# A change to a kernel

A Trainium2 kernel in raw Bass. Each change is traced through the code before it is run; then its result is given, and at the end why.

## The inputs

From the reference program:

~~~python
D_MODEL = 1024
BATCH = 1
SEQ = 256
DEPTH = 1
M_HEADS = 4
M_HEAD_DIM = D_MODEL // (2 * M_HEADS)
M_CHUNK = 64
CONV_W = 4
A_HEADS = 8
A_KV_GROUPS = 2
A_HPG = A_HEADS // A_KV_GROUPS
A_HEAD_DIM = D_MODEL // (2 * A_HEADS)
CMP_BLOCK = 32
CMP_STRIDE = 16
SEL_BLOCK = 64
SEL_TOP_N = 16
WINDOW = 512
Q_BLOCK = 128
FORCED_BONUS = 1e3
NUM_BUCKETS = 32
MAX_DISTANCE = 128
N_EXPERTS = 32
TOP_K = 4
D_EXPERT = D_MODEL
SWIGLU_LIMIT = 7.0
SWIGLU_ALPHA = 1.702
EXPERT_ROWS = 128
EPS = 1e-6
D_MIX = M_HEADS * M_HEAD_DIM + A_HEADS * A_HEAD_DIM
SPLIT_SIZES = (
    M_HEADS * M_HEAD_DIM,
    M_HEADS * M_HEAD_DIM,
    M_HEADS * M_HEAD_DIM,
    M_HEADS * M_HEAD_DIM,
    M_HEADS,
    M_HEADS,
    A_HEADS * A_HEAD_DIM,
    A_KV_GROUPS * A_HEAD_DIM,
    A_KV_GROUPS * A_HEAD_DIM,
    A_KV_GROUPS * A_HEAD_DIM,
    A_KV_GROUPS * A_HEAD_DIM,
    A_KV_GROUPS * A_HEAD_DIM,
    A_KV_GROUPS * A_HEAD_DIM,
    A_HEADS * 3,
)
D_IN = sum(SPLIT_SIZES)
DEPTH_2 = 2
def setup_inputs(seed=0):
    out = dict(first_inputs(seed))
    for name, value in second_inputs(seed + 1).items():
        if name != "x":
            out[name + "_2"] = value
    return out
def setup_inputs(seed=0):
    import zlib
    import numpy as np
    out = dict(_drawn_inputs(seed))
    spreads = {}
    factors = {'g_post_ffn': 3.16,
     'pos_cmp_k': 8.0,
     'b_router': 3.717,
     'b_up': 8.0,
     'b_down': 8.0,
     'q_norm_g_2': 8.0,
     'k_norm_g_2': 7.055,
     'lambda_q1_2': 3.279,
     'subln_g_2': 4.251,
     'b_rg_2': 8.0,
     'b_ig_2': 8.0,
     'rec_norm_g_2': 3.858,
     'norm_ffn_g_2': 3.72}
    for name, (base, spread) in spreads.items():
        noise = np.random.default_rng([zlib.crc32(name.encode()), seed]).standard_normal(out[name].shape)
        drawn = base * np.exp(spread * noise) if base else spread * noise
        out[name] = __import__('jax').numpy.asarray(drawn.astype(out[name].dtype))
    for name, factor in factors.items():
        out[name] = (out[name] * factor).astype(out[name].dtype)
    return out
~~~

## The kernel

This version passes the check below. Parts that the changes do not touch are left out, as marked.

~~~python
import math
from contextlib import ExitStack
import numpy as np
import concourse.bass as bass
from concourse import mybir
F32 = mybir.dt.float32
I32 = mybir.dt.int32
ALU = mybir.AluOpType
ACT = mybir.ActivationFunctionType
AX_X = mybir.AxisListType.X
P = 128
D = 1024
CHUNKS = D // P
S = 256
TT = S // P
META = 16
T2 = META + S
# ... lines 18 to 33 left out
L2 = 2
H2, HD2 = 4, 64
ROPE = 16
REC = 512
FF = 2816
NF = FF // P
# ... lines 40 to 49 left out
    at, out = 0, {}
# ... lines 51 to 56 left out
    half = BUCKETS // 2
# ... lines 58 to 62 left out
    at, width = const_at()
# ... lines 64 to 103 left out
    out, at = {}, 0
# ... lines 105 to 108 left out
def spread(ap, n):
    return ap.unsqueeze(1).broadcast_to([ap.shape[0], n, ap.shape[1]])
# ... lines 111 to 142 left out
p_turned pt_ready pv_made ya_ready y_made y_out sq_y_ready y_summed x1_ready
var_ready y_var n2_var n2_sq n2_summed h2_turned h2_rows routed logits_ready logit_exp_in logit_exp gates_ready
# ... lines 145 to 147 left out
AGAIN = {
    "m_sq": ("params_turned", 1), "m_summed": ("params_ready", 1), "m_root": ("x_turned", 1), "m_y": ("trel_made", 1),
    "m_x": ("residual_ready", 1), "n_sq": ("trel_copied", 1), "n_summed": ("cmp_bias_made", 1),
    "n_root": ("cmp_bias_ready", 1), "n_h": ("bias_turned", 1), "xr_made": ("z_made", 15), "xr_out": ("z_out", 15),
    "gt_made": ("bias_ready", 1), "gt_out": ("sq_ready", 1), "rows_made": ("norm_summed", 1), "rows_sq": ("var_ready", 1),
    "rows_summed": ("rstd_ready", 1), "rows_root": ("c_sig", 1), "rows_free": ("c_silu", 1), "roped": ("ada_made", 1),
    "rows_turned": ("ada_rest_made", 1), "qk_in": ("mod_ready", 1), "xc_ready": ("h_ready", 8),
    "gates_made": ("h2_ready", 8), "gates_sig": ("scored", 8), "lru_exp": ("max_ready", 8), "mult_in": ("prob_ready", 8),
    "mult_out": ("prob_scaled", 8), "gelu_in": ("p_turned", 8), "gelu_sig": ("pt_ready", 8), "rec_sq": ("pv_made", 8),
    "rec_mean": ("conv_ready", 4), "rec_root": ("conv_sig", 4), "rec_ready": ("qk_ready", 4), "v_made": ("kcv_ready", 1),
    "v_out": ("cmp_made", 1), "scored2": ("cmp_out", 1), "max2": ("gate_abs", 1), "prob2": ("rows_ready", 1),
    "mixed2": ("a_turned", 1), "turned2": ("a_ready", 1), "at2": ("gate_log", 1), "o2_made": ("rows_spread", 4),
    "tail_scored": ("decay_in", 4), "tail_max": ("decay_ready", 4), "tail_prob": ("decay_masked", 4),
    "tail_mixed": ("floor_ready", 4), "tail_turned": ("qk_made", 4), "tail_t": ("w_ready", 4), "o2_tail": ("num_made", 4),
# ... lines 162 to 168 stand in the diff
          w_cmp_k, w_cmp_v, pos_cmp_k, pos_cmp_v, rel_bias, w_out, w_router, b_router, w_up, b_up,
          w_down, b_down, meta_tokens_2, norm_mix_g_2, w_in_2, q_norm_g_2, k_norm_g_2, lambda_q1_2,
          lambda_k1_2, lambda_q2_2, lambda_k2_2, subln_g_2, conv_w_2, conv_b_2, w_rg_2, b_rg_2,
          w_ig_2, b_ig_2, lru_L_2, rec_norm_g_2, w_out_2, norm_ffn_g_2, w_gu_2, w_down_2,
# ... lines 173 to 175 left out
    r2, n2 = rows_at(ROWS2, n1)
# ... lines 177 to 179 left out
    with ExitStack() as ctx:
# ... lines 181 to 184 left out
        pb = [ctx.enter_context(nc.psum_tensor(f"bank{i}", [P, 512], F32)) for i in range(8)]
# ... lines 186 to 188 left out
        PC = sb("param_cols", [P, n_cols])
        xT = sb("xT", [P, CHUNKS, T2])
        ones = sb("ones", [P, P])
        eps = sb("eps", [P, 1])
        mean_d = sb("mean_d", [P, P])
        hT = sb("hT", [P, CHUNKS, T2])
        sq = sb("sq", [P, CHUNKS, T2])
        yT = sb("yT", [P, CHUNKS, T2])
        rstd = sb("rstd", [P, T2])
        mod = sb("modulation", [P, 48])
        gt1 = sb("gt1", [P, CHUNKS])
        gt2 = sb("gt2", [P, CHUNKS])
# ... lines 201 to 209 left out
        xv = xT[:, :, 0:S]
        hv, sqv, yv = hT[:, :, 0:S], sq[:, :, 0:S], yT[:, :, 0:S]
# ... lines 212 to 231 left out
        ZC = in_spare(8 * (3 + S)).rearrange("p (k n) -> p k n", k=8)
# ... lines 233 to 247 left out
        GA = b1("branch_gates", [P, TT, 24])
# ... lines 249 to 275 left out
        two = ExitStack()
# ... lines 277 to 320 left out
        def sync_block1(sp):
# ... lines 322 to 330 left out
            for name, src in rows.items():
                a = r1[name]
                sp.dma_start(PR1[a:a + ROWS1[name], :], src).then_inc(s["params_in"], 16)
            for a, src in ((0, pos_cmp_k), (CMP_BLOCK, pos_cmp_v)):
                for half in (0, AD):
                    sp.dma_start(POSR[a:a + CMP_BLOCK, half:half + AD], src[0]).then_inc(s["params_in"], 16)
# ... lines 337 to 343 left out
        def scalar_loads(act):
# ... lines 345 to 352 left out
            for name, src in rows.items():
                a = r2[name] - n1
                act.dma_start(PR2[a:a + ROWS2[name], :], src).then_inc(s["params2_in"], 16)
            act.dma_start(wr[:], w_router[0].rearrange("(k p) n -> p k n", p=P)).then_inc(s["small_in"], 16)
            act.dma_start(brr[:], b_router).then_inc(s["small_in"], 16)
            for i, (dst, src) in enumerate(((LQ, lambda_q1_2), (LK, lambda_k1_2), (LQ, lambda_q2_2), (LK, lambda_k2_2))):
                act.dma_start(dst[2 * (i // 2):2 * (i // 2) + 2, :], src).then_inc(s["small_in"], 16)
        def gpsimd_block1(pool):
# ... lines 361 to 365 left out
            pool.memset(eps[:], EPS).then_inc(s["const_ready"], 1)
# ... lines 367 to 369 left out
            for h in range(MH):
                pool.wait_ge(s["decay_ready"], h + 1)
                blocks = DE[:, h % 2, 0:384].rearrange("p (b j) -> p b j", b=3)[:, 0:3:2, :]
                pool.tensor_tensor(blocks, blocks, spread(C["causal"], 2), ALU.mult).then_inc(s["decay_masked"], 1)
        def scalar_block1(act):
            st = Steps(act, s["steps_a"])
            def root(summed, bank, done):
                act.wait_ge(s[summed], 1)
                act.activation(rstd[:, 0:S], bank[:, 0:S], ACT.Sqrt, bias=eps[:]).then_inc(s[done], 1)
            act.wait_ge(s["c_turned"], 1)
            act.activation(sc[:], pb[4][:, 448:448 + CHUNKS], ACT.Sigmoid).then_inc(s["c_sig"], 1)
# ... lines 381 to 390 left out
            act.activation(TR, pb[5][0:AH, 0:384], ACT.Copy).then_inc(s["trel_copied"], 1)
# ... lines 392 to 396 left out
            for dst, src in ((WCK, w_cmp_k), (WCV, w_cmp_v)):
                act.dma_start(dst, src[0].rearrange("(m odd) d e -> (odd d) m e", odd=2)).then_inc(s["cmp_w_in"], 16)
# ... lines 399 to 404 left out
            def pair(u):
# ... lines 406 to 411 left out
            act.activation(GA[:], pb[1][:, 0:48].rearrange("p (t n) -> p t n", t=2), ACT.Sigmoid).then_inc(s["z_out"], 1)
            def conv_sigmoid(j):
# ... lines 414 to 416 left out
                act.activation(SG[:, j % 2, :, :], CV[:, 2 * j:2 * j + 2, :], ACT.Sigmoid).then_inc(s["conv_sig"], 1)
            for j in range(4):
# ... lines 419 to 421 left out
                act.activation(ZC[:, 2 * j:2 * j + 2, 3:3 + S], pair(2 + j), ACT.Copy).then_inc(s["z_out"], 1)
            z_wait(6)
            act.activation(KCV[:], pair(6), ACT.Copy).then_inc(s["z_out"], 1)
            conv_sigmoid(0)
            z_wait(7)
            act.activation(QT[:, 0:2, :], pair(7), ACT.Copy, scale=AD ** -0.5).then_inc(s["z_out"], 1)
            z_wait(8)
            act.activation(QT[:, 2:4, :], pair(8), ACT.Copy, scale=AD ** -0.5).then_inc(s["z_out"], 1)
# ... lines 430 to 445 left out
            for j in range(2):
                z_wait(11 + j)
                act.activation(VM[:, :, 256 * j:256 * j + 256], pair(11 + j), ACT.Copy).then_inc(s["z_out"], 1)
            conv_sigmoid(3)
            for j in range(2):
                z_wait(13 + j)
                act.activation(SO[:, 2 * j:2 * j + 2, :], pair(13 + j), ACT.Sigmoid).then_inc(s["z_out"], 1)
# ... lines 453 to 455 left out
            for h in range(MH):
                act.wait_ge(s["decay_in"], h + 1)
                act.activation(DE[:, h % 2, :], DE[:, h % 2, :], ACT.Exp, scale=-1.0).then_inc(s["decay_ready"], 1)
                act.activation(EN[:, h % 2, :], pb[h][:, S:2 * S], ACT.Exp, scale=-1.0).then_inc(s["floor_ready"], 1)
# ... lines 460 to 481 left out
            def heads_out(c):
                act.wait_ge(s["pv_made"], 2 * c + 2)
                act.activation(yv[:, 4 + c, :], pb[4 + c % 2][:, 0:S], ACT.Copy).then_inc(s["ya_ready"], 1)
# ... lines 485 to 495 left out
            for j in range(4):
                act.wait_ge(s["y_made"], j + 1)
                act.activation(hv[:, 2 * j:2 * j + 2, :], pb[j][:].rearrange("p (k n) -> p k n", k=2), ACT.Copy).then_inc(s["y_out"], 1)
            root("y_summed", pb[4], "y_var")
            root("n2_summed", pb[5], "n2_var")
            for b in range(4):
                act.wait_ge(s["h2_turned"], b + 1)
                act.activation(h2[:, b // 2, 512 * (b % 2):512 * (b % 2) + 512], pb[b][:], ACT.Copy).then_inc(s["h2_rows"], 1)
# ... lines 504 to 510 left out
            act.activation(gtT[:], pb[5][0:E, 0:S], ACT.Copy).then_inc(s["gates_t"], 1)
        def vector_block1(dve):
            st = Steps(dve, s["steps_v"])
            tt, ts, stt = dve.tensor_tensor, dve.tensor_scalar, dve.scalar_tensor_tensor
# ... lines 515 to 521 left out
            tt(sqv, xv, xv, ALU.mult).then_inc(s["sq_ready"], 1)
            dve.wait_ge(s["var_ready"], 1)
            dve.reciprocal(rstd[:, 0:S], rstd[:, 0:S]).then_inc(s["rstd_ready"], 1)
# ... lines 525 to 527 left out
            dve.tensor_copy(PC[:, pos_at:n_cols], pb[4][:, n1:n1 + 64]).then_inc(s["params_ready"], 1)
# ... lines 529 to 540 left out
            for k in range(CHUNKS):
                ts(hv[:, k, :], sqv[:, k, :], A1[:, k:k + 1], mod[:, k:k + 1], ALU.mult, ALU.add).then_inc(s["h_ready"], 1)
            def conv(j):
                dve.wait_ge(s["z_out"], 3 + j)
                cw = lambda w, ch: PC[:, r1["conv_qk"] + 8 * w + ch:r1["conv_qk"] + 8 * w + ch + 1]
                for w in (3, 2, 1, 0):
                    for ch in (2 * j, 2 * j + 1):
                        src = ZC[:, ch, w:w + S]
# ... lines 549 to 605 left out
            stt(A2[:], mod[:, 32:40], 1.0, pc("g_pre_ffn", CHUNKS), ALU.add, ALU.mult).then_inc(s["mod_ready"], 1)
# ... lines 607 to 620 left out
            def head_out(h):
# ... lines 622 to 629 left out
                tt(yv[:, h, :], bank[:, 0:S], dd, ALU.mult).then_inc(s["ym_ready"], 1)
# ... lines 631 to 651 left out
            for par in range(2):
                gate = GA[:].rearrange("p q (hh par b) -> p par q hh b", par=2, b=3)[:, par, :, :, 0]
# ... lines 654 to 686 left out
            for j in range(4):
                dve.wait_ge(s["y_out"], j + 1)
                part = hv[:, 2 * j:2 * j + 2, :]
                tt(sqv[:, 2 * j:2 * j + 2, :], part, part, ALU.mult).then_inc(s["sq_y_ready"], 1)
            def square(k):
                dve.wait_ge(s["x1_ready"], k + 1)
                tt(sqv[:, k, :], xv[:, k, :], xv[:, k, :], ALU.mult).then_inc(s["n2_sq"], 1)
            dve.wait_ge(s["y_var"], 1)
            st(dve.reciprocal(rstd[:, 0:S], rstd[:, 0:S]))
            st(tt(sqv, hv, spread(rstd[:, 0:S], CHUNKS), ALU.mult))
            for k in range(CHUNKS):
                stt(xv[:, k, :], sqv[:, k, :], gt1[:, k:k + 1], xv[:, k, :], ALU.mult, ALU.add).then_inc(s["x1_ready"], 1)
# ... lines 699 to 701 left out
            dve.wait_ge(s["n2_var"], 1)
            st(dve.reciprocal(rstd[:, 0:S], rstd[:, 0:S]))
            st(tt(sqv, xv, spread(rstd[:, 0:S], CHUNKS), ALU.mult))
            for k in range(CHUNKS):
                ts(hv[:, k, :], sqv[:, k, :], A2[:, k:k + 1], mod[:, 24 + k:25 + k], ALU.mult, ALU.add).then_inc(s["h2_ready"], 1)
# ... lines 707 to 737 left out
            stt(lru_c[:, 0, :], lru, -1.0, lru, ALU.mult, ALU.min).then_inc(s["lam_in"], 1)
# ... lines 739 to 777 left out
        def tensor_block1(pe):
# ... lines 779 to 1047 left out
            mm(pb[4][:, 0:2], lam_sum[:, 1:2].broadcast_to([4, P]), C["pair"][0:4, :], start=True, stop=True).then_inc(s["lam_made"], 1)
# ... lines 1049 to 1068 left out
        def sync_experts(sp):
            for j in FIRST:
# ... lines 1071 to 1075 left out
                dst, src = expert_slab(0, j)
                sp.dma_start(dst, src).then_inc(slot_in[j], 16)
            sp.wait_ge(s["table_ready"], 1)
            with sp.Fori(1, E) as e:
                before = sp.value_load(table[0:1, 2, bass.ds(e - 1, 1)], min_val=1, max_val=ITEMS)
                for j in range(EXPERT_SLABS):
                    sp.wait_ge(expert_used, EXPERT_SLABS * before + (j + 1))
                    dst, src = expert_slab(e, j)
                    sp.dma_start(dst, src).then_inc(slot_in[j], 16)
# ... lines 1085 to 1162 left out
        def scalar_pass(act, q, count):
            def rows_in(i):
                act.wait_ge(q["gathered"], i + 1)
                act.activation(xrow[:], bankG[:], ACT.Copy).then_inc(q["x_copied"], 1)
# ... lines 1167 to 1172 left out
            with act.Fori(0, count) as i:
                act.wait_ge(q["u_free"], i + 2)
                act.activation(sg[:], gl[:], ACT.Sigmoid, scale=ALPHA).then_inc(q["sig_ready"], 1)
# ... lines 1176 to 1179 left out
                act.activation(pgt[:], bankG[:, 0:S], ACT.Copy).then_inc(q["pg_rows"], 1)
                act.wait_ge(expert_used, EXPERT_SLABS * i + 2 * EXPERT_SLABS)
                act.activation(ye[:], bankY[:], ACT.Copy).then_inc(q["y_rows"], 1)
# ... lines 1183 to 1186 left out
        def vector_pass(dve, q, count):
            ts = dve.tensor_scalar
# ... lines 1189 to 1194 left out
            def one_hot(e):
                dve.tensor_copy(hot[:], cst[0:2 * E, bass.ds(cat["twice"][0] + e, 1)].broadcast_to([2 * E, CAP])).then_inc(q["hot_ready"], 1)
# ... lines 1197 to 1202 left out
            with dve.Fori(0, count) as i:
# ... lines 1204 to 1214 left out
                ts(ln[:], bankU1[:], LIMIT, -LIMIT, ALU.min, ALU.max).then_inc(q["u_free"], 1)
# ... lines 1216 to 1232 left out
        PB = b3("probs2", [P, 2, 2, 416])
# ... lines 1234 to 1236 left out
        WG = b3("w_gates2", [P, 2, 4, HD2])
# ... lines 1238 to 1243 left out
        FA = b3("ffn_act", [P, NF, T2])
        three.close()
        QT2, KT2 = QK[:, 0:4, :], QK[:, 4:8, :]
        FS = PB[:].rearrange("p a c n -> p (a c n)")[:, 0:4 * T2].rearrange("p (k n) -> p k n", k=4)
        flat_fa = FA[:].rearrange("p k n -> p (k n)")
        XR = flat_fa[:, 0:4 * (T2 + 3)].rearrange("p (k n) -> p k n", k=4)
        FSv = flat_fa[:, 0:4 * T2].rearrange("p (k n) -> p k n", k=4)
        part = lambda i: flat_fa[:, 1100 + 4 * T2 * i:1100 + 4 * T2 * (i + 1)].rearrange("p (k n) -> p k n", k=4)
        XC, GT, RG, IG = (part(i) for i in range(4))
        INNER = sq[:, 0:4, :]
        WORK = QK[:, 0:4, :]
        flat_sq, flat_y, flat_h = (v[:].rearrange("p k n -> p (k n)") for v in (sq, yT, hT))
# ... lines 1256 to 1270 left out
        RT = in_dead(128).rearrange("p (g d) -> p g d", g=8)
        TA = in_dead(5 * HD2).rearrange("p (j d) -> p j d", j=5)
        TB = in_dead(5 * ROPE).rearrange("p (j d) -> p j d", j=5)
        GTL = in_dead(L2 * HD2).rearrange("p (l d) -> p l d", l=L2)
# ... lines 1275 to 1281 stand in the diff
            old = AGAIN[name]
            return t2[name], (old[1] if old else 0) + n
        COLUMNS2 = [1536, 1792, 2048, 2304, 512, 768, 0, 256, 1024, 1280]
        def layer_slab(l, i):
# ... lines 1286 to 1294 left out
        def slab_done(l, i):
            if i < 2:
                return at("xr_made", 4 * l + 2 * i + 2)
            if i < 4:
                return at("gt_made", 4 * l + 2 * (i - 2) + 2)
# ... lines 1300 to 1307 left out
            return at("down_made", 8 * l + (i - 36) // 2 + 1)
        def o_rows(l, t):
            return 3 * l + t + 1
        def sync_block2(sp):
            last = EXPERT_SLABS * passes(sp)
            for n in range(L2 * LAYER_SLABS):
# ... lines 1314 to 1318 left out
                k, w, src = layer_slab(l, i)
                sp.dma_start(slab(n % SLOTS, k, w), src.rearrange("(k p) n -> p k n", p=P)).then_inc(slot_in[n % SLOTS], 16)
# ... lines 1321 to 1323 left out
                a = slice(512 * half, 512 * half + 512)
                sp.dma_start(rows_of[:, :, a], outb[:, :, a]).then_inc(t2["stored"], 16)
            sp.wait_ge(t2["stored"], 32)
# ... lines 1327 to 1333 stand in the diff
                pe.wait_ge(*at(sem, count))
# ... lines 1335 to 1342 stand in the diff
                pe.wait_ge(slot_in[slot], 16 * (before + 4 * l + i // SLOTS + 1))
                return slab(slot, 8, 256) if i < 36 else slab(slot, 11, P)
            for l in range(L2):
                n = NEEDED[l]
                def chunk(bank, w, m, src, columns, made=None):
                    for k in range(CHUNKS):
                        if made:
                            pe.wait_ge(*at(made, 8 * l + k + 1))
                        ins = mm(bank[:, 0:columns], w[:, k, P * m:P * m + P], src[:, k, 0:columns], start=(k == 0), stop=(k == CHUNKS - 1))
                    return ins
                def row_tile(bank, a, w, t):
# ... lines 1354 to 1365 stand in the diff
                    if c == 3:
                        pe.wait_ge(*at("gates_sig", 4 * l + 1))
                    for half in range(2):
                        for r in range(2):
                            q = slice(HD2 * half, HD2 * half + HD2)
                            ins = mm(pb[a + r][q, 0:T2], WG[q, r, c, :], XC[q, c, :], start=True, stop=True)
                    ins.then_inc(t2["gates_made"], 1)
                w_k, w_q = [], []
                w_k.append(slab_in(l, 4))
                pe.wait_ge(*at("xr_out", 4 * l + 2))
                for t in range(2):
                    row_tile(t, 0, w_k[0], t)
                pe.wait_ge(t2["gate_w_in"], 64 * (l + 1))
                pe.wait_ge(*at("xr_out", 4 * l + 4))
                pe.wait_ge(*at("gt_out", 4 * l + 4))
                for c in range(3):
                    lru_gates(c)
                w_k.append(slab_in(l, 5))
# ... lines 1384 to 1514 left out
                for m in range(4, CHUNKS):
                    if m % 2 == 0:
                        w_o.append(slab_in(l, 10 + m // 2))
                    if m == 7:
                        pe.wait_ge(*at("out2_added", 8 * l + 1))
                    rec_half(m, w_o[m // 2])
                    att_half(m, w_o[m // 2])
                    mean_part(3, m - 4, n, "f_sq", 8 * l + m - 3, "f_summed")
# ... lines 1523 to 1534 stand in the diff
                    for t in range(TT):
                        for i in range(4):
                            ins = tp(pb[4 + 2 * half + t][:, P * i:P * i + P], xT[:, 4 * half + i, P * t:P * t + P], ident)
                        ins.then_inc(t2["x_out"], 1)
                pe.wait_ge(*at("gu_out", 11 * l + 10))
                for m in range(CHUNKS):
                    for half in range(2):
                        w = slab_in(l, 36 + 2 * m + half)
                        for k in range(11):
# ... lines 1544 to 1587 stand in the diff
                    act.activation(RG[:, c, :], pb[a][:, 0:T2], ACT.Sigmoid, bias=PC[:, r2["b_rg_2"] + 4 * l + c:r2["b_rg_2"] + 4 * l + c + 1])
                    act.activation(IG[:, c, :], pb[a + 1][:, 0:T2], ACT.Sigmoid, bias=PC[:, r2["b_ig_2"] + 4 * l + c:r2["b_ig_2"] + 4 * l + c + 1])\
                       .then_inc(t2["gates_sig"], 1)
                def row_bank(j):
                    return pb[(0, 1, 4, 5, 0)[j]][:, 0:512 if j < 4 else 256]
                def row_squares(j):
# ... lines 1594 to 1597 left out
                    act.activation(SQR[:, j % 2, 0:bank.shape[1]], bank, ACT.Square).then_inc(t2["rows_sq"], 1)
                def row_root(j):
                    act.wait_ge(*at("rows_summed", 5 * l + j + 1))
                    g = 8 if j < 4 else 4
                    root(SS[:, j, 0:g], SS[:, j, 0:g], 1.0 / HD2).then_inc(t2["rows_root"], 1)
# ... lines 1603 to 1617 left out
                act.activation(INNER[:, :, 0:n], INNER[:, :, 0:n], ACT.Sigmoid, scale=2.0 * math.sqrt(2.0 / math.pi)).then_inc(t2["gelu_sig"], 1)
# ... lines 1619 to 1628 left out
                act.activation(FSv, FSv, ACT.Sqrt).then_inc(t2["mult_out"], 1)
# ... lines 1630 to 1640 left out
                def values_in(t):
                    act.wait_ge(*at("v_made", 3 * l + t + 1))
                    if t < 2:
                        act.activation(V2[:, t, :], pb[(7, 2)[t]][:], ACT.Copy).then_inc(t2["v_out"], 1)
# ... lines 1645 to 1657 left out
                def turned_in(h):
# ... lines 1659 to 1662 left out
                    act.activation(ATM[:, h % 2, :], pb[1][0:48, 384:512], ACT.Copy).then_inc(t2["at2"], 1)
# ... lines 1664 to 1677 left out
                root(rstd[:, 0:n], pb[0][:, 0:n], 1.0 / REC).then_inc(t2["rec_root"], 1)
# ... lines 1679 to 1681 left out
                if l == 0:
                    act.wait_ge(*at("tail_turned", 1))
                    act.activation(ATT[:], pb[3][0:META, 256:384], ACT.Copy).then_inc(t2["tail_t"], 1)
# ... lines 1685 to 1692 left out
                if l == 0:
                    act.wait_ge(*at("o2_tail", 1))
                    for h in range(H2):
                        ins = act.activation(OQT[:, P * h:P * h + P], pb[3][0:META, P * h:P * h + P], ACT.Square, accum_out=SOUT[0:META, 2, h:h + 1])
                st(out_squares(3))
                tiles = [SOUT[:, 0:2, :]] + ([SOUT[0:META, 2, :]] if l == 0 else [])
# ... lines 1699 to 1715 stand in the diff
                act.activation(outb[:, t, 512 * half:512 * half + 512], pb[4 + b][:], ACT.Copy).then_inc(t2["rows_out"], 1)
# ... lines 1717 to 1747 stand in the diff
                for j, scale, g in ((0, 1.0, GQ[:, 1, l, :]), (2, HD2 ** -0.5, GQ[:, 0, l, :])):
                    stt(TA[:, j:j + 2, :], cos[:, 0:2, :], scale, spread(g, 2), ALU.mult, ALU.mult)
                    stt(TB[:, j:j + 2, low], sin[:, 0:2, low], scale, spread(g[:, high], 2), ALU.mult, ALU.mult)
                    stt(TB[:, j:j + 2, high], sin[:, 0:2, high], scale, spread(g[:, low], 2), ALU.mult, ALU.mult)
# ... lines 1752 to 1757 stand in the diff
                        for c in (2 * pair, 2 * pair + 1):
                            src, cw = XR[:, c, w:w + T2], col("conv_w_2", 16 * l + 4 * w + c)
                            if w == 3:
                                ins = ts(XC[:, c, :], src, cw, col("conv_b_2", 4 * l + c), ALU.mult, ALU.add)
                            else:
                                ins = stt(XC[:, c, :], src, cw, XC[:, c, :], ALU.mult, ALU.add)
# ... lines 1764 to 1769 stand in the diff
                st(ts(inner, inner, 0.044715, 1.0, ALU.mult, ALU.add))
                tt(inner, inner, g, ALU.mult).then_inc(t2["gelu_in"], 1)
                def row_sums(j):
                    dve.wait_ge(*at("rows_sq", 5 * l + j + 1))
                    g = 8 if j < 4 else 4
                    dve.tensor_reduce(SS[:, j, 0:g], SQR[:, j % 2, 0:HD2 * g].rearrange("p (g d) -> p g d", g=g), AX_X, ALU.add)\
                       .then_inc(t2["rows_summed"], 1)
                def row_rope(j):
                    g = 8 if j < 4 else 4
                    bank = pb[(0, 1, 4, 5, 0)[j]][:, 0:HD2 * g].rearrange("p (g d) -> p g d", g=g)
                    rows = (QN[:, j, :] if j < 4 else TN).rearrange("p (g d) -> p g d", g=g)
                    dve.wait_ge(*at("rows_root", 5 * l + j + 1))
                    st(dve.reciprocal(SS[:, j, 0:g], SS[:, j, 0:g]))
                    tt(rows, bank, spread_last(SS[:, j, 0:g], HD2), ALU.mult).then_inc(t2["rows_free"], 1)
                    dve.wait_ge(*at("rows_free", 5 * l + j + 1))
                    tt(RT[:, 0:g, low], rows[:, :, high], spread(TB[:, j, low], g), ALU.mult)
                    st(tt(RT[:, 0:g, high], rows[:, :, low], spread(TB[:, j, high], g), ALU.mult))
                    st(tt(rows, rows, spread(TA[:, j, :], g), ALU.mult))
# ... lines 1788 to 1794 left out
                stt(FSv, WORK, 1.0, FSv, ALU.add, ALU.mult).then_inc(t2["mult_in"], 1)
# ... lines 1796 to 1815 left out
                tt(sq[:, 4:8, 0:n], rec, rec, ALU.mult).then_inc(t2["rec_sq"], 1)
# ... lines 1817 to 1826 left out
                def mix(h):
# ... lines 1828 to 1836 left out
                    stt(PM[:, h % 2, 32:32 + META], q[:, 400:416], sums[:, 3:4], p[:, 400:416], ALU.mult, ALU.add).then_inc(t2["mixed2"], 1)
# ... lines 1838 to 1844 left out
                if l == 0:
# ... lines 1846 to 1849 left out
                    stt(PL[:, 2, :], PL[:, 1, :], SMT[:, 1:2], PL[:, 0, :], ALU.mult, ALU.add).then_inc(t2["tail_mixed"], 1)
# ... lines 1851 to 1864 left out
                if l == 0:
                    st(ins)
                    ins = dve.reciprocal(SOUT[0:META, 2, :], SOUT[0:META, 2, :])
# ... lines 1868 to 1872 left out
                for t in tiles:
                    m = P if t < 2 else META
                    dve.wait_ge(*at("o2_turned", o_rows(l, t)))
                    src = pb[(1, 7, 3)[t]][:, 0:H2 * m].rearrange("p (h r) -> p h r", h=H2)
                    ts(yT[:, 0:4, P * t:P * t + m], src, gains[:, l:l + 1], None, ALU.mult).then_inc(t2["att_ready"], 1)
                for m in range(CHUNKS):
                    dve.wait_ge(*at("out2_made", 8 * l + m + 1))
                    x = xT[:, m, 0:n]
                    tt(x, pb[OUT2_BANKS[m]][:, 0:n], x, ALU.add).then_inc(t2["out2_added"], 1)
                    dve.wait_ge(*at("out2_added", 8 * l + m + 1))
                    tt(sq[:, m, 0:n], x, x, ALU.mult).then_inc(t2["f_sq"], 1)
# ... lines 1884 to 1892 stand in the diff
                        ins = tt(gs, pb[4 * (j % 2) + m][:, 0:n], gs, ALU.mult)
                    st(ins)
                    for m in range(2):
                        ins = tt(FA[:, 2 * j + m, 0:n], pb[4 * (j % 2) + 2 + m][:, 0:n], FS[:, 2 * (j % 2) + m, 0:n], ALU.mult)
                    ins.then_inc(t2["gu_out"], 1)
# ... lines 1898 to 1904 stand in the diff
        block = ctx.enter_context(nc.Block())
        @block.sync
        def _(sp):
            sync_block1(sp)
            sync_experts(sp)
            sync_block2(sp)
# ... lines 1911 to 1916 stand in the diff
            scalar_block1(act)
            scalar_experts(act)
            scalar_block2(act)
# ... lines 1920 to 1929 left out
_INS = ['x', 'c', 'w_ada', 'b_ada', 'g_pre_mix', 'g_post_mix', 'g_pre_ffn', 'g_post_ffn', 'w_in', 'b_gates', 'conv_qk',
        'w_cmp_k', 'w_cmp_v', 'pos_cmp_k', 'pos_cmp_v', 'rel_bias', 'w_out', 'w_router', 'b_router', 'w_up', 'b_up',
        'w_down', 'b_down', 'meta_tokens_2', 'norm_mix_g_2', 'w_in_2', 'q_norm_g_2', 'k_norm_g_2', 'lambda_q1_2',
        'lambda_k1_2', 'lambda_q2_2', 'lambda_k2_2', 'subln_g_2', 'conv_w_2', 'conv_b_2', 'w_rg_2', 'b_rg_2',
        'w_ig_2', 'b_ig_2', 'lru_L_2', 'rec_norm_g_2', 'w_out_2', 'norm_ffn_g_2', 'w_gu_2', 'w_down_2']
# ... lines 1935 to 1953 left out
~~~

## The check

Each version is built for the chip and then run in the instruction-level simulator with its race detector on. The run must end, and the outputs must be finite and agree with the reference within bounds. A version can fail by a data race, a semaphore race, a deadlock, NaN or inf, wrong values, a read of memory that it has not written, or a refusal by the build. The simulator fills memory that was never written with NaN and refuses most reads of bytes that still belong to an earlier tile.

## Change 1, to the kernel above

~~~diff
--- before.py
+++ after.py
@@ -162,7 +162,7 @@
     "o2_root": ("ym_ready", 4), "o2_rows": ("cmp_scored", 1), "o2_turned": ("cmp_logit", 1), "att_ready": ("cmp_exp", 1),
     "out2_made": ("cmp_prob", 1), "out2_added": ("cmp_turned", 1), "f_sq": ("cmp_pt", 1), "f_summed": ("ya_ready", 4),
     "f_root": ("y_made", 4), "f_h": ("y_out", 4), "gu_made": ("sq_y_ready", 4), "g_sig": ("y_summed", 1),
-    "gu_out": ("x1_ready", 8), "down_made": ("y_var", 1), "down_added": ("n2_var", 1), "gate_w_in": None, "gains_in": None,
+    "gu_out": ("x1_ready", 8), "down_made": ("y_var", 1), "down_added": ("n2_var", 1), "n_u": None, "f_u": None, "m_part": None, "g_scaled": None, "gate_w_in": None, "gains_in": None,
     "x_out": ("n2_sq", 8), "rows_out": ("n2_summed", 1), "stored": None, "steps2": None, "steps2_a": None,
 }
 def build(nc, x, c, w_ada, b_ada, g_pre_mix, g_post_mix, g_pre_ffn, g_post_ffn, w_in, b_gates, conv_qk,
@@ -1275,7 +1275,8 @@
         GQ = wr[:].rearrange("p k e -> p (k e)")[:, 0:2 * L2 * HD2].rearrange("p (a l d) -> p a l d", a=2, l=L2)
         outb = QK[:].rearrange("p k n -> p (k n)")[:, 0:TT * D].rearrange("p (t d) -> p t d", t=TT)
         OUT2_BANKS = (6, 0, 4, 5, 2, 7, 1, 6)
-        DOWN_BANKS = (4, 5, 6, 7, 0, 1, 2, 3)
+        GATE_BANKS = (5, 6, 7, 4)
+        DOWN_BANKS = ((4, 5, 6, 7, 0, 1, 5, 6), (4, 5, 6, 7, 0, 1, 2, 3))
         NEEDED = (T2, S)
         t2 = {n: (s[v[0]] if v else ctx.enter_context(nc.semaphore(n))) for n, v in AGAIN.items()}
         def at(name, n):
@@ -1327,7 +1328,7 @@
         def tensor_block2(pe):
             mm, tp, ident = pe.matmul, pe.transpose, C["ident"]
             for k in range(CHUNKS):
-                pe.wait_ge(*at("m_sq", k // 2 + 1))
+                pe.wait_ge(*at("m_y", k // 2 + 1))
                 ins = mm(pb[0][:, 0:S], ones[:], sq[:, k, 0:S], start=(k == 0), stop=(k == CHUNKS - 1))
             ins.then_inc(t2["m_summed"], 1)
             def mean_part(bank, k, n, sem, count, done):
@@ -1335,8 +1336,6 @@
                 ins = mm(pb[bank][:, 0:n], ones[:], sq[:, k, 0:n], start=(k == 0), stop=(k == CHUNKS - 1), skip_group_check=True)
                 if k == CHUNKS - 1:
                     ins.then_inc(t2[done], 1)
-            for k in range(CHUNKS):
-                mean_part(4, k, T2, "n_sq", k + 1, "n_summed")
             def slab_in(l, i):
                 slot = i % SLOTS
                 before = filled_before(slot) + (E if slot < EXPERT_SLABS else 0)
@@ -1354,12 +1353,24 @@
                     for k in range(CHUNKS):
                         ins = mm(pb[bank][:, a:a + 256], hT[:, k, P * t:P * t + P], w[:, k, :], start=(k == 0), stop=(k == CHUNKS - 1))
                     return ins
-                for c in range(4):
-                    w = slab_in(l, c // 2)
-                    chunk(pb[c], w, c % 2, hT, T2, "n_h" if c == 0 else None).then_inc(t2["xr_made"], 1)
+                if l:
+                    pe.wait_ge(*at("down_added", 6))
+                w_x = [slab_in(l, 0), slab_in(l, 1)]
+                for k in range(CHUNKS):
+                    pe.wait_ge(*at("n_u", 8 * l + k + 1))
+                    for c in range(4):
+                        ins = mm(pb[c][:, 0:T2], w_x[c // 2][:, k, P * (c % 2):P * (c % 2) + P], yT[:, k, :], start=(k == 0), stop=(k == CHUNKS - 1))
+                        if k == CHUNKS - 1:
+                            ins.then_inc(t2["xr_made"], 1)
+                    if l == 0 and k:
+                        mean_part(4, k - 1, T2, "n_sq", k, "n_summed")
+                mean_part(4, CHUNKS - 1, T2, "n_sq", 8 * l + 8, "n_summed")
                 for c in range(4):
                     w = slab_in(l, 2 + c // 2)
-                    chunk(pb[4 + c], w, c % 2, hT, n).then_inc(t2["gt_made"], 1)
+                    if c == 3:
+                        pe.wait_ge(*at("n_root", l + 1))
+                    chunk(pb[GATE_BANKS[c]], w, c % 2, yT, n).then_inc(t2["gt_made"], 1)
+                pe.wait_ge(*at("n_h", 8 * l + 8))
                 def lru_gates(c):
                     a = (2, 4, 6, 2)[c]
                     pe.wait_ge(*at("xc_ready", 2 * l + c // 2 + 1))
@@ -1523,12 +1534,16 @@
                 for k in range(4, CHUNKS):
                     mean_part(3, k, n, "f_sq", 8 * l + k + 1, "f_summed")
                 for j in range(NF // 2):
+                    if j == 1:
+                        pe.wait_ge(*at("f_h", 8 * l + 8))
                     if j >= 2:
                         pe.wait_ge(*at("gu_out", 11 * l + j - 1))
                     for r in range(2):
                         w = slab_in(l, 14 + 2 * j + r)
                         for m in range(2):
-                            ins = chunk(pb[4 * (j % 2) + 2 * r + m], w, m, hT, n, "f_h" if j + r + m == 0 else None)
+                            if j == 0 and r + m == 2:
+                                pe.wait_ge(*at("f_root", l + 1))
+                            ins = chunk(pb[4 * (j % 2) + 2 * r + m], w, m, yT if j else hT, n, "f_u" if j + r + m == 0 else None)
                     ins.then_inc(t2["gu_made"], 1)
                 def final_rows(half):
                     pe.wait_ge(*at("down_added", 8 * l + 4 * half + 4))
@@ -1544,44 +1559,45 @@
                             kk = 11 * half + k
                             if m == 0 and kk == NF - 2:
                                 pe.wait_ge(*at("gu_out", 11 * l + 11))
-                            ins = mm(pb[DOWN_BANKS[m]][:, 0:n], w[:, k, :], FA[:, kk, 0:n], start=(kk == 0), stop=(kk == NF - 1))
+                            ins = mm(pb[DOWN_BANKS[l][m]][:, 0:n], w[:, k, :], FA[:, kk, 0:n], start=(kk == 0), stop=(kk == NF - 1))
                     ins.then_inc(t2["down_made"], 1)
                     if l == 0 and m >= 1:
                         mean_part(4, m - 1, T2, "n_sq", 8 + m, "n_summed")
                     if l == 1 and m == 5:
                         final_rows(0)
-                if l == 0:
-                    mean_part(4, CHUNKS - 1, T2, "n_sq", 16, "n_summed")
-                else:
+                if l == 1:
                     final_rows(1)
+        def gpsimd_block2(pool):
+            pool.wait_ge(*at("m_y", 1))
+            for i, src in enumerate((q_norm_g_2, k_norm_g_2)):
+                pool.dma_start(GQ[:, i, :, :], src.unsqueeze(0).broadcast_to([P, L2, HD2])).then_inc(t2["gains_in"], 16)
+                pool.dma_start(GTL[HD2 * i:HD2 * i + HD2, :, :], src.unsqueeze(0).broadcast_to([HD2, L2, HD2])).then_inc(t2["gains_in"], 16)
+            for l in range(L2):
+                if l:
+                    pool.wait_ge(*at("gates_made", 4 * l))
+                for r, src in enumerate((w_rg_2, w_ig_2)):
+                    for half in range(2):
+                        pool.dma_start(WG[HD2 * half:HD2 * half + HD2, r, :, :],
+                                       src[l].rearrange("(a two) d e -> two d a e", two=2)[half]).then_inc(t2["gate_w_in"], 16)
+            pool.wait_ge(t2["gains_in"], 64)
+            pool.wait_ge(t2["gate_w_in"], 64 * L2)
         def scalar_block2(act):
             st = Steps(act, t2["steps2_a"])
             def root(dst, src, scale):
                 return act.activation(dst, src, ACT.Sqrt, bias=eps[:], scale=scale)
-            def gate_weights(l):
-                for r, src in enumerate((w_rg_2, w_ig_2)):
-                    for half in range(2):
-                        act.dma_start(WG[HD2 * half:HD2 * half + HD2, r, :, :],
-                                      src[l].rearrange("(a two) d e -> two d a e", two=2)[half]).then_inc(t2["gate_w_in"], 16)
             for b in range(4):
-                act.activation(yv[:, 2 * b:2 * b + 2, :], pb[4 + b][:].rearrange("p (k n) -> p k n", k=2), ACT.Copy).then_inc(t2["m_y"], 1)
-            for i, src in enumerate((q_norm_g_2, k_norm_g_2)):
-                act.dma_start(GQ[:, i, :, :], src.unsqueeze(0).broadcast_to([P, L2, HD2])).then_inc(t2["gains_in"], 16)
-                act.dma_start(GTL[HD2 * i:HD2 * i + HD2, :, :], src.unsqueeze(0).broadcast_to([HD2, L2, HD2])).then_inc(t2["gains_in"], 16)
-            gate_weights(0)
+                act.activation(sqv[:, 2 * b:2 * b + 2, :], pb[4 + b][:].rearrange("p (k n) -> p k n", k=2), ACT.Square).then_inc(t2["m_y"], 1)
+            act.activation(rstd[:, T2 - 1:T2], eps[:], ACT.Sqrt)
             act.wait_ge(*at("m_summed", 1))
             root(rstd[:, 0:S], pb[0][:, 0:S], 1.0 / D).then_inc(t2["m_root"], 1)
+            for k in range(CHUNKS):
+                act.wait_ge(*at("m_x", k + 1))
+                act.activation(yT[:, k, :], xT[:, k, :], ACT.Copy, scale=PC[:, r2["norm_mix_g_2"] + k:r2["norm_mix_g_2"] + k + 1]).then_inc(t2["n_u"], 1)
+                act.activation(sq[:, k, :], xT[:, k, :], ACT.Square).then_inc(t2["n_sq"], 1)
             for l in range(L2):
                 n = NEEDED[l]
                 act.wait_ge(*at("n_summed", l + 1))
                 root(rstd[:], pb[4][:, 0:T2], 1.0 / D).then_inc(t2["n_root"], 1)
-                for c in range(4):
-                    act.wait_ge(*at("xr_made", 4 * l + c + 1))
-                    act.activation(XR[:, c, 3:3 + META], pb[c][:, S:T2], ACT.Copy)
-                    act.activation(XR[:, c, 3 + META:3 + T2], pb[c][:, 0:S], ACT.Copy).then_inc(t2["xr_out"], 1)
-                for c in range(4):
-                    act.wait_ge(*at("gt_made", 4 * l + c + 1))
-                    act.activation(GT[:, c, 0:n], pb[4 + c][:, 0:n], ACT.Copy).then_inc(t2["gt_out"], 1)
                 def lru_sigmoid(c):
                     a = (2, 4, 6, 2)[c]
                     act.wait_ge(*at("gates_made", 4 * l + c + 1))
@@ -1699,17 +1715,28 @@
                 for v in tiles:
                     ins = root(v, v, 1.0 / P) if v.shape[0] == P else act.activation(v, v, ACT.Sqrt, bias=eps[0:META, :], scale=1.0 / P)
                 ins.then_inc(t2["o2_root"], 1)
+                for k in range(CHUNKS):
+                    act.wait_ge(*at("out2_added", 8 * l + k + 1))
+                    act.activation(hT[:, k, 0:n], xT[:, k, 0:n], ACT.Copy, scale=PC[:, r2["norm_ffn_g_2"] + 8 * l + k:r2["norm_ffn_g_2"] + 8 * l + k + 1])\
+                       .then_inc(t2["f_u"], 1)
                 act.wait_ge(*at("f_summed", l + 1))
                 root(rstd[:, 0:n], pb[3][:, 0:n], 1.0 / D).then_inc(t2["f_root"], 1)
-                if l + 1 < L2:
-                    gate_weights(l + 1)
                 for j in range(NF // 2):
-                    act.wait_ge(*at("gu_made", 11 * l + j + 1))
+                    if j:
+                        act.wait_ge(*at("gu_made", 11 * l + j + 1))
+                    else:
+                        act.wait_ge(t2["g_scaled"], l + 1)
                     if j >= 2:
                         act.wait_ge(*at("gu_out", 11 * l + j - 1))
                     for m in range(2):
-                        ins = act.activation(FS[:, 2 * (j % 2) + m, 0:n], pb[4 * (j % 2) + m][:, 0:n], ACT.Sigmoid)
+                        gate = pb[4 * (j % 2) + m][:, 0:n] if j else sq[:, m, 0:n]
+                        ins = act.activation(FS[:, 2 * (j % 2) + m, 0:n], gate, ACT.Sigmoid)
                     ins.then_inc(t2["g_sig"], 1)
+                if l + 1 < L2:
+                    for k in range(CHUNKS):
+                        act.wait_ge(*at("down_added", 8 * l + k + 1))
+                        gain = r2["norm_mix_g_2"] + 8 * (l + 1) + k
+                        act.activation(yT[:, k, :], xT[:, k, :], ACT.Copy, scale=PC[:, gain:gain + 1]).then_inc(t2["n_u"], 1)
             for b in range(4):
                 act.wait_ge(*at("x_out", b + 1))
                 half, t = b // 2, b % 2
@@ -1717,31 +1744,24 @@
         def vector_block2(dve):
             tt, ts, stt = dve.tensor_tensor, dve.tensor_scalar, dve.scalar_tensor_tensor
             st = Steps(dve, t2["steps2"])
-            for b in range(4):
-                dve.wait_ge(*at("m_y", b + 1))
-                y = yv[:, 2 * b:2 * b + 2, :]
-                tt(sqv[:, 2 * b:2 * b + 2, :], y, y, ALU.mult).then_inc(t2["m_sq"], 1)
+            for k in range(CHUNKS):
+                dve.wait_ge(*at("m_y", k // 2 + 1))
+                ts(hv[:, k, :], pb[4 + k // 2][:, S * (k % 2):S * (k % 2) + S], gt2[:, k:k + 1], None, ALU.mult)
             dve.wait_ge(*at("m_root", 1))
             st(dve.reciprocal(rstd[:, 0:S], rstd[:, 0:S]))
-            st(tt(sqv, yv, spread(rstd[:, 0:S], CHUNKS), ALU.mult))
-            def square(k):
-                dve.wait_ge(*at("m_x", k + 1))
-                tt(sq[:, k, :], xT[:, k, :], xT[:, k, :], ALU.mult).then_inc(t2["n_sq"], 1)
+            def add_part(k):
+                dve.wait_ge(t2["m_part"], k + 1)
+                tt(xv[:, k, :], hv[:, k, :], xv[:, k, :], ALU.add).then_inc(t2["m_x"], 1)
             for k in range(CHUNKS):
-                stt(xv[:, k, :], sqv[:, k, :], gt2[:, k:k + 1], xv[:, k, :], ALU.mult, ALU.add).then_inc(t2["m_x"], 1)
-                if k >= 1:
-                    square(k - 1)
-            square(CHUNKS - 1)
+                tt(hv[:, k, :], hv[:, k, :], rstd[:, 0:S], ALU.mult).then_inc(t2["m_part"], 1)
+                if k:
+                    add_part(k - 1)
+            add_part(CHUNKS - 1)
             dve.memset(PM[:], 0.0)
             for l in range(L2):
                 n = NEEDED[l]
                 col = lambda name, k: PC[:, r2[name] + k:r2[name] + k + 1]
                 st(dve.memset(XR[:, :, 0:3], 0.0))
-                dve.wait_ge(*at("n_root", l + 1))
-                st(dve.reciprocal(rstd[:], rstd[:]))
-                for k in range(CHUNKS):
-                    ins = stt(hT[:, k, :], xT[:, k, :], col("norm_mix_g_2", 8 * l + k), rstd[:], ALU.mult, ALU.mult)
-                    ins.then_inc(t2["n_h"], 1)
                 dve.wait_ge(t2["gains_in"], 64)
                 cos, sin = C["cos"].rearrange("p (t d) -> p t d", t=3), C["sin"].rearrange("p (t d) -> p t d", t=3)
                 low, high = slice(0, ROPE // 2), slice(ROPE // 2, ROPE)
@@ -1752,6 +1772,17 @@
                 tt(TA[:, 4, :], cos[:, 2, :], GTL[:, l, :], ALU.mult)
                 tt(TB[:, 4, low], sin[:, 2, low], GTL[:, l, high], ALU.mult)
                 st(tt(TB[:, 4, high], sin[:, 2, high], GTL[:, l, low], ALU.mult))
+                dve.wait_ge(*at("n_root", l + 1))
+                st(dve.reciprocal(rstd[:], rstd[:]))
+                for c in range(4):
+                    dve.wait_ge(*at("xr_made", 4 * l + c + 1))
+                    tt(XR[:, c, 3:3 + META], pb[c][:, S:T2], rstd[:, S:T2], ALU.mult)
+                    tt(XR[:, c, 3 + META:3 + T2], pb[c][:, 0:S], rstd[:, 0:S], ALU.mult).then_inc(t2["xr_out"], 1)
+                for k in range(CHUNKS):
+                    stt(hT[:, k, :], xT[:, k, :], col("norm_mix_g_2", 8 * l + k), rstd[:], ALU.mult, ALU.mult).then_inc(t2["n_h"], 1)
+                def gate_in(c):
+                    dve.wait_ge(*at("gt_made", 4 * l + c + 1))
+                    tt(GT[:, c, 0:n], pb[GATE_BANKS[c]][:, 0:n], rstd[:, 0:n], ALU.mult).then_inc(t2["gt_out"], 1)
                 for pair in range(2):
                     dve.wait_ge(*at("xr_out", 4 * l + 2 * pair + 2))
                     for w in (3, 2, 1, 0):
@@ -1764,6 +1795,8 @@
                         if w:
                             st(ins)
                     ins.then_inc(t2["xc_ready"], 1)
+                    gate_in(2 * pair)
+                    gate_in(2 * pair + 1)
                 g, inner = GT[:, :, 0:n], INNER[:, :, 0:n]
                 dve.wait_ge(*at("gt_out", 4 * l + 4))
                 st(tt(inner, g, g, ALU.mult))
@@ -1884,9 +1917,22 @@
                 dve.wait_ge(*at("f_root", l + 1))
                 st(dve.reciprocal(rstd[:, 0:n], rstd[:, 0:n]))
                 for k in range(CHUNKS):
-                    ins = stt(hT[:, k, 0:n], xT[:, k, 0:n], col("norm_ffn_g_2", 8 * l + k), rstd[:, 0:n], ALU.mult, ALU.mult)
+                    ins = stt(yT[:, k, 0:n], xT[:, k, 0:n], col("norm_ffn_g_2", 8 * l + k), rstd[:, 0:n], ALU.mult, ALU.mult)
                     ins.then_inc(t2["f_h"], 1)
-                for j in range(NF // 2):
+                dve.wait_ge(*at("gu_made", 11 * l + 1))
+                for m in range(2):
+                    ins = tt(sq[:, m, 0:n], pb[m][:, 0:n], rstd[:, 0:n], ALU.mult)
+                ins.then_inc(t2["g_scaled"], 1)
+                for m in range(2):
+                    tt(FA[:, m, 0:n], pb[2 + m][:, 0:n], rstd[:, 0:n], ALU.mult)
+                dve.wait_ge(*at("g_sig", 11 * l + 1))
+                for m in range(2):
+                    ins = tt(FS[:, m, 0:n], sq[:, m, 0:n], FS[:, m, 0:n], ALU.mult)
+                st(ins)
+                for m in range(2):
+                    ins = tt(FA[:, m, 0:n], FA[:, m, 0:n], FS[:, m, 0:n], ALU.mult)
+                ins.then_inc(t2["gu_out"], 1)
+                for j in range(1, NF // 2):
                     dve.wait_ge(*at("g_sig", 11 * l + j + 1))
                     for m in range(2):
                         gs = FS[:, 2 * (j % 2) + m, 0:n]
@@ -1898,7 +1944,7 @@
                 for m in range(CHUNKS):
                     dve.wait_ge(*at("down_made", 8 * l + m + 1))
                     x = xT[:, m, 0:n]
-                    tt(x, pb[DOWN_BANKS[m]][:, 0:n], x, ALU.add).then_inc(t2["down_added"], 1)
+                    tt(x, pb[DOWN_BANKS[l][m]][:, 0:n], x, ALU.add).then_inc(t2["down_added"], 1)
                     if l == 0:
                         dve.wait_ge(*at("down_added", m + 1))
                         tt(sq[:, m, :], x, x, ALU.mult).then_inc(t2["n_sq"], 1)
@@ -1911,6 +1957,7 @@
         @block.gpsimd
         def _(pool):
             gpsimd_block1(pool)
+            gpsimd_block2(pool)
         @block.scalar
         def _(act):
             scalar_loads(act)
~~~

### Trace

1. Inventory, in diff order.
 - AGAIN: four fresh semaphores, `n_u`, `f_u`, `m_part`, `g_scaled`.
 - `GATE_BANKS` is added; `DOWN_BANKS` becomes one tuple per layer.
 - TensorE: `m_summed` waits on `m_y`; the up-front `n_sq` sums go; the xr product runs k-outer on yT into banks 0-3; gates use yT and banks 5,6,7,4; FFN j=0 uses hT, later j yT; the down banks and the tail sum change.
 - GpSimd: `gpsimd_block2` takes over the gain and gate-weight DMAs.
 - ScalarE: Square into sq, a one-column Sqrt, `n_u`/`n_sq`, `f_u`; the XR and GT copies go.
 - VectorE: gt2 scaling into hT, `m_part`, XR/GT scaling, the split j=0 of the FFN.

2. Expert output. ScalarE squares bank 4+b into `sqv` and raises `m_y`. VectorE waits `m_y` k//2+1 before `ts(hv[:, k, :], pb[4 + k // 2]...`. For k=0 it reads bank 4 after the Square of bank 4 completed, while ScalarE is on bank 5 or later; for k=7 it needs all four. No bank meets two engines. TensorE sums `sq[:, k, 0:S]` under the same counts, into bank 0.

3. Are the hT writes, which carry no semaphore, read too early by `tt(hv..., rstd...)`? The Trainium skill states that a VectorE read-after-write needs a semaphore. `st(dve.reciprocal(...))` lies between, and its completion follows the earlier writes on the strict-FIFO engine. `add_part(k)` waits `m_part` k+1 explicitly. Algebra: (y·gt2)·rstd + x, as before.

4. ScalarE's `rstd[:, T2 - 1:T2]` is column 271; `m_root` writes columns 0-255. The next write of column 271 is `root(rstd[:])`, after `n_summed`, hence after later ScalarE increments of `n_sq`. VectorE reads column 271 only after `n_root`.

5. `n_u`, layer 0: ScalarE waits `m_x` k+1 and writes yT and `sq[:, k, :]`. Is TensorE still reading sq for `m_summed`? No: `m_x` follows `m_root`, which follows `m_summed`. A Copy with a per-partition scale is a pointer operand that ScalarE takes. xT's meta columns were read whole by the old squares at the same stage, and `m_x` comes from that same VectorE stream.

6. TensorE, layer 0: k=0 waits `n_u` 1 and writes banks 0-3; bank 0's old sum was read before `m_root`, upstream of `n_u`. Sum k-1 waits `n_sq` k; the last waits 8. Bank 4 had its last VectorE read before `m_x`. `xr_made` rises c=0..3 only at k=7, so `slab_done`'s counts 2 and 4 still mean both columns of a slab are finished.

7. Gates: banks 5, 6, 7 are free in layer 0 because `n_u` 8 follows all the hT staging. Bank 4 at c=3 waits `n_root`, so ScalarE has read the sum. Then `n_h` 8 is awaited before row tiles use hT, and `xr_out`/`gt_out` waits still precede reuse of the banks.

8. VectorE in the layer: TA/TB come first and need only the gains. Then `n_root`, reciprocal with st, `xr_made` 1..4, XR, hT, the conv of pair 0, gates 0 and 1. Does TensorE's gate product need anything VectorE emits after waiting on it? It needs slabs, yT and `n_root`; no cycle. Scaling columns after the product is right, since rstd is per token along the free axis and the gain per channel sits in yT.

9. PM's memset runs while ScalarE fills yT. PM is set once and must survive both layers, whereas yT is overwritten in full each layer, so sharing would already break. The definitions of the flat views are left out. GTL must also survive into layer 1.

10. GpSimd: four gain DMAs give 64 and four per layer give 64(l+1), matching the waits. It starts on `m_y` 1, raised by ScalarE after its whole expert pass; the four-bank loop has no further waits, so the old issue point carried no more dependencies. Layer 1 waits `gates_made` 4, so all reads of WG are over. No cast or transpose is involved.

11. FFN: ScalarE writes hT after `out2_added` k+1; this needs `out2_made`, thus completed attention and recurrence. TensorE j=0 waits `f_u` for each k, which also frees banks 0, 1, 2 of out2. Bank 3 (r=m=1) waits `f_root`. VectorE writes yT after `f_root`, when all products reading the mixed yT are done; j=1 waits `f_h` 8.

12. j=0 tail: VectorE waits `gu_made`, scales banks 0-1 into sq[0:2] (its sums finished) and banks 2-3 into FA, raises `g_scaled`; ScalarE makes sigmoid from sq into FS; VectorE multiplies sq·FS, st, FA·FS, `gu_out` 1. The FA read is safe behind that st. The value is silu(g)·u. j=2 waits `gu_out` 1, j=10 waits 9, and the total reaches 11.

13. Down, layer 0: m=6 reuses bank 5, last read for m=1; at m=5 the sum of chunk 4 waited `n_sq` 13, past that read. m=7 reuses bank 6 (m=2); the sum at m=6 waited 14. Bank 4's sum starts after `n_sq` 9, behind the read of m=0.

14. Layer 1 entry: ScalarE, past every `g_sig`, waits `down_added` k+1 and writes yT; the gate/up products on yT ended before any down product. TensorE waits `down_added` 6, freeing banks 0 (m=4) and 1 (m=5). The last sum waits `n_sq` 16. Gate banks 5 and 6 (m=6, 7) are clear because `n_u` 16 needs `down_added` 8.

15. Does `n_sq`, raised by ScalarE for 1-8 and VectorE for 9-16, mix increments? VectorE's are behind `n_root`, which needs all eight earlier ones. Ordered.

16. Forecast: no fault found. Riskiest is ScalarE's early write of hT for `f_u`, closed by `act.wait_ge(*at("out2_added", 8 * l + k + 1))`; the semaphore total and hidden views leave some doubt. A pass is expected.

Verdict before the run: it passes the check (chance of passing: 80 in 100).

### Result

The version passed the check. It also gave the right result on a Trainium2 chip.

## Why change 1 passed

A near version failed with a data race:

~~~text
PsumBankConflict: PSUM bank conflict (core 0): PE WRITE(bank3) and the earlier Activation READ(bank3) both use PSUM bank 3, partitions 0-31, and nothing orders them: the earlier instruction is Activation instruction #437 and engine PE is only synchronized with Activation instructions through #436.
Prior Instruction I-1022 : ACT Activation wait:S[ya_ready]>=5 out=[dt.float32@rstd_set:[[272, 128], [1, 272]]] in=[dt.float32@bank3_set:[[512, 128], [1, 272]], dt.float32@eps_set:[[1, 128], [1, 1]], 0.0009765625, 0] func=ActivationFunctionType.Sqrt  update:S[y_made]++1
[cut]
~~~

From that version to this one:

~~~diff
--- before.py
+++ after.py
@@ -1542,4 +1542,6 @@
                         w = slab_in(l, 14 + 2 * j + r)
                         for m in range(2):
+                            if j == 0 and r + m == 2:
+                                pe.wait_ge(*at("f_root", l + 1))
                             ins = chunk(pb[4 * (j % 2) + 2 * r + m], w, m, yT if j else hT, n, "f_u" if j + r + m == 0 else None)
                     ins.then_inc(t2["gu_made"], 1)
~~~

FFN tile `j == 0` now starts on unscaled `hT`, before the norm's root exists, so its first three products can run beside ScalarE's `root(rstd[:, 0:n], pb[3][:, 0:n], 1.0 / D)`. The index `4 * (j % 2) + 2 * r + m` gives bank 3 only for r = m = 1, the bank that holds the `f_summed` sum. `pe.wait_ge(*at("f_root", l + 1))`, placed under `j == 0 and r + m == 2`, keeps that product behind the root's read.

The near version lacks those two lines, and its message shows what they prevent. The Sqrt waits `ya_ready` >= 5, which is `f_summed` for layer 0 (4 + 1), reads `bank3` with scale 0.0009765625 = 1/1024, and raises `y_made`, the semaphore of `f_root`. TensorE is ordered only through Activation #436, likely the last `f_u` copy; the root is #437.

The rule is in the PSUM page: two engines on one bank and quadrant at the same time collide, so a semaphore must separate them. The page describes a collision error and wrong data on a chip; no chip run of the near version is shown.

The trace in hindsight. The forecast was right, and step 11 decided it: "Bank 3 (r=m=1) waits `f_root`" is the line that the near version lacks.

Step 11 is false for bank 0 where it says of j=0's `f_u` waits "which also frees banks 0, 1, 2 of out2". The first write to bank 0 waits only for `f_u` 1, which implies `out2_added` 1, the read of bank 6; bank 0 is read for m=1, at `out2_added` 2. What frees it is the earlier `mean_part(3, k, n, "f_sq", 8 * l + k + 1, "f_summed")`, whose last trip waits `f_sq` 8, after all eight adds.

Step 12 lists `g_scaled` after the FA writes; the code raises it on the second sq product, before them, which is enough because ScalarE reads only sq.

Step 9 is wrong that the definitions of the flat views are left out: `flat_sq, flat_y, flat_h` are printed, though `PM` and `in_dead`, among others, are not. Step 9 on `PM` and `GTL` rested on those left-out definitions. The result settles that doubt and the semaphore total.

To carry over. When a product is moved ahead of a norm's root, check for each PSUM bank it writes whether another engine still reads the norm's sum there, and find the wait issued before the first write to that bank, not before a later one.
